# Earlier start of the hi/lo weight split in layer 0's second query chunk, with the conditioning-weight ring and schedule moved to match

A Trainium2 kernel in raw Bass, reviewed for correctness before it was run.

## The reference

~~~python
import jax, jax.numpy as jnp
from jax import lax
import numpy as np
D_MODEL = 2048
BATCH = 1
SEQ = 256
DEPTH = 2
POOL_WIDTH = D_MODEL // 2
POOL_WINDOWS = (2, 4, 8, 16)
POOL_GROUP = POOL_WIDTH // len(POOL_WINDOWS)
HEAD_DIM = 128
N_HEADS = (D_MODEL - POOL_WIDTH) // HEAD_DIM
N_KV = 2
GROUP_SIZE = N_HEADS // N_KV
ATT_WIDTH = N_HEADS * HEAD_DIM
KV_WIDTH = N_KV * HEAD_DIM
CMP_LEN = 32
CMP_STRIDE = 16
SLC_LEN = 64
SLC_TOPK = 16
WIN = 512
Q_BLOCK = 128
SLC_Q_CHUNK = 32
D_FF = -(-8 * D_MODEL // (3 * 256)) * 256
IN_COLS = POOL_WIDTH + ATT_WIDTH + 6 * KV_WIDTH + 3 * N_HEADS
NORM_EPS = 1e-6
NEG_INF = -1e30
FORCE_BONUS = 1e3
kernel_name = "hymba_pool_nsa_alibi_adaln_block"
def rmsnorm(x, g):
    x32 = x.astype(jnp.float32)
    y = x32 * lax.rsqrt(jnp.mean(x32 * x32, axis=-1, keepdims=True) + NORM_EPS)
    return (y * g.astype(jnp.float32)).astype(x.dtype)
def masked_softmax(s, mask):
    s = jnp.where(mask, s, NEG_INF)
    p = jax.nn.softmax(s, axis=-1)
    return jnp.where(mask, p, 0.0)
def alibi_slopes():
    sl = 2.0 ** (-8.0 * np.arange(1, N_HEADS + 1) / N_HEADS)
    return jnp.asarray(sl, jnp.float32).reshape(N_KV, GROUP_SIZE)
def split_points():
    sizes = [POOL_WIDTH, ATT_WIDTH] + [KV_WIDTH] * 6 + [3 * N_HEADS]
    return [int(v) for v in np.cumsum(sizes)[:-1]]
def pool_mixer(u, w_pool, pool_scale):
    B, T, _ = u.shape
    u32 = u.astype(jnp.float32)
    cs = jnp.pad(jnp.cumsum(u32, axis=1), ((0, 0), (1, 0), (0, 0)))
    t = np.arange(T)
    outs = []
    for gi, w in enumerate(POOL_WINDOWS):
        sl = slice(gi * POOL_GROUP, (gi + 1) * POOL_GROUP)
        c_g = cs[..., sl]
        lo = np.maximum(t + 1 - w, 0)
        cnt = jnp.asarray((t + 1 - lo).astype(np.float32))
        mean = (c_g[:, 1:] - c_g[:, lo]) / cnt[None, :, None]
        outs.append(mean - u32[..., sl])
    pooled = jnp.stack(outs, axis=2).astype(u.dtype)
    mixed = jnp.einsum('btgc,gcd->btgd', pooled, w_pool)
    return mixed.reshape(B, T, POOL_WIDTH) * pool_scale
def compress(k, pe, w1, w2):
    B, T, G, dh = k.shape
    n_cmp = (T - CMP_LEN) // CMP_STRIDE + 1
    idx = np.arange(n_cmp)[:, None] * CMP_STRIDE + np.arange(CMP_LEN)[None, :]
    blocks = k[:, idx] + pe[None, None, :, None, :]
    flat = blocks.transpose(0, 1, 3, 2, 4).reshape(B, n_cmp, G, CMP_LEN * dh)
    return jax.nn.silu(flat @ w1) @ w2
def nsa_mixer(q, kc, vc, ks, vs, kw, vw, gate_logits, q_gain, k_gain, pe_cmp, w_cmp1, w_cmp2):
    B, T = q.shape[:2]
    G, R, dh = N_KV, GROUP_SIZE, HEAD_DIM
    scale = dh ** -0.5
    slopes = alibi_slopes()
    qg = rmsnorm(q, q_gain).reshape(B, T, G, R, dh)
    t = np.arange(T)
    kcmp = rmsnorm(compress(kc, pe_cmp[0], w_cmp1[0], w_cmp2[0]), k_gain[0])
    vcmp = compress(vc, pe_cmp[1], w_cmp1[1], w_cmp2[1])
    n_cmp = kcmp.shape[1]
    end_pos = np.arange(n_cmp) * CMP_STRIDE + CMP_LEN - 1
    dist_c = (t[:, None] - end_pos[None, :]).astype(np.float32)
    s = jnp.einsum('btgrd,bcgd->bgrtc', qg, kcmp).astype(jnp.float32) * scale
    s = s - slopes[None, :, :, None, None] * jnp.asarray(dist_c)[None, None, None]
    p_cmp = masked_softmax(s, jnp.asarray(dist_c >= 0)[None, None, None])
    o_cmp = jnp.einsum('bgrtc,bcgd->btgrd', p_cmp.astype(vcmp.dtype), vcmp)
    n_slc = T // SLC_LEN
    n_sel = min(SLC_TOPK, n_slc)
    cst = np.arange(n_cmp) * CMP_STRIDE
    sst = np.arange(n_slc) * SLC_LEN
    overlap = ((cst[:, None] < sst[None, :] + SLC_LEN) & (cst[:, None] + CMP_LEN > sst[None, :]))
    imp = jnp.einsum('bgrtc,cs->bgts', p_cmp, jnp.asarray(overlap.astype(np.float32)))
    cur = t // SLC_LEN
    jb = np.arange(n_slc)
    valid = sst[None, :] <= t[:, None]
    forced = (jb[None, :] == 0) | (jb[None, :] == cur[:, None]) | (jb[None, :] == cur[:, None] - 1)
    score = jnp.where(jnp.asarray(valid), imp + FORCE_BONUS * jnp.asarray(forced.astype(np.float32)), NEG_INF)
    idx = lax.top_k(score, n_sel)[1]
    ks_n = rmsnorm(ks, k_gain[1])
    kblk = ks_n.reshape(B, n_slc, SLC_LEN, G, dh).transpose(0, 3, 1, 2, 4)
    vblk = vs.reshape(B, n_slc, SLC_LEN, G, dh).transpose(0, 3, 1, 2, 4)
    nq = T // SLC_Q_CHUNK
    q_ch = qg.reshape(B, nq, SLC_Q_CHUNK, G, R, dh).transpose(1, 0, 3, 2, 4, 5)
    idx_ch = idx.reshape(B, G, nq, SLC_Q_CHUNK, n_sel).transpose(2, 0, 1, 3, 4)
    t_ch = jnp.asarray(t.reshape(nq, SLC_Q_CHUNK).astype(np.int32))
    bi = jnp.arange(B)[:, None, None, None]
    gi = jnp.arange(G)[None, :, None, None]
    offs = jnp.arange(SLC_LEN, dtype=jnp.int32)
    def sel_chunk(args):
        qc, ic, tc = args
        ksel = kblk[bi, gi, ic].reshape(B, G, SLC_Q_CHUNK, n_sel * SLC_LEN, dh)
        vsel = vblk[bi, gi, ic].reshape(B, G, SLC_Q_CHUNK, n_sel * SLC_LEN, dh)
        pos = (ic[..., None] * SLC_LEN + offs).reshape(B, G, SLC_Q_CHUNK, n_sel * SLC_LEN)
        dist = tc[None, None, :, None] - pos
        sc = jnp.einsum('bgqrd,bgqkd->bgrqk', qc, ksel).astype(jnp.float32) * scale
        sc = sc - slopes[None, :, :, None, None] * dist[:, :, None].astype(jnp.float32)
        pr = masked_softmax(sc, (dist >= 0)[:, :, None])
        return jnp.einsum('bgrqk,bgqkd->bqgrd', pr.astype(vsel.dtype), vsel)
    o_slc = lax.map(sel_chunk, (q_ch, idx_ch, t_ch))
    o_slc = o_slc.transpose(1, 0, 2, 3, 4, 5).reshape(B, T, G, R, dh)
    kw_n = rmsnorm(kw, k_gain[2])
    nb = T // Q_BLOCK
    nwb = WIN // Q_BLOCK
    def band(a):
        ab = jnp.pad(a.reshape(B, nb, Q_BLOCK, G, dh), ((0, 0), (nwb, 0), (0, 0), (0, 0), (0, 0)))
        return jnp.concatenate([ab[:, i:i + nb] for i in range(nwb + 1)], axis=2)
    kband, vband = band(kw_n), band(vw)
    jq = np.arange(nb)
    kpos = (jq[:, None] - nwb) * Q_BLOCK + np.arange((nwb + 1) * Q_BLOCK)[None, :]
    tq = jq[:, None] * Q_BLOCK + np.arange(Q_BLOCK)[None, :]
    dist_w = tq[:, :, None] - kpos[:, None, :]
    mask_w = (dist_w >= 0) & (dist_w < WIN) & (kpos[:, None, :] >= 0)
    qw = qg.reshape(B, nb, Q_BLOCK, G, R, dh)
    sw = jnp.einsum('bjqgrd,bjkgd->bjgrqk', qw, kband).astype(jnp.float32) * scale
    sw = sw - slopes[None, None, :, :, None, None] * jnp.asarray(dist_w.astype(np.float32))[None, :, None, None]
    pw = masked_softmax(sw, jnp.asarray(mask_w)[None, :, None, None])
    o_win = jnp.einsum('bjgrqk,bjkgd->bjqgrd', pw.astype(vband.dtype), vband).reshape(B, T, G, R, dh)
    g = jax.nn.sigmoid(gate_logits.reshape(B, T, G, R, 3))
    o = g[..., 0:1] * o_cmp + g[..., 1:2] * o_slc + g[..., 2:3] * o_win
    return o.reshape(B, T, ATT_WIDTH)
def setup_inputs(seed: int = 0) -> dict:
    key = jax.random.key(seed)
    ks = jax.random.split(key, 17)
    f32 = jnp.float32
    nrm = lambda k, shape, s: jax.random.normal(k, shape, f32) * s
    L = DEPTH
    return {
        "x": nrm(ks[0], (BATCH, SEQ, D_MODEL), 1.0),
        "c": nrm(ks[1], (BATCH, D_MODEL), 1.0),
        "w_ada": nrm(ks[2], (L, D_MODEL, 6 * D_MODEL), 0.5 * D_MODEL ** -0.5),
        "b_ada": nrm(ks[3], (L, 6 * D_MODEL), 0.02),
        "norm_g": 1.0 + nrm(ks[4], (L, 2, D_MODEL), 0.05),
        "w_in": nrm(ks[5], (L, D_MODEL, IN_COLS), D_MODEL ** -0.5),
        "q_gain": 1.0 + nrm(ks[6], (L, HEAD_DIM), 0.05),
        "k_gain": 1.0 + nrm(ks[7], (L, 3, HEAD_DIM), 0.05),
        "pe_cmp": nrm(ks[8], (L, 2, CMP_LEN, HEAD_DIM), 0.5),
        "w_cmp1": nrm(ks[9], (L, 2, CMP_LEN * HEAD_DIM, HEAD_DIM), (CMP_LEN * HEAD_DIM) ** -0.5),
        "w_cmp2": nrm(ks[10], (L, 2, HEAD_DIM, HEAD_DIM), HEAD_DIM ** -0.5),
        "w_pool": nrm(ks[11], (L, len(POOL_WINDOWS), POOL_GROUP, POOL_GROUP), POOL_GROUP ** -0.5),
        "pool_scale": 1.0 + nrm(ks[12], (L, POOL_WIDTH), 0.05),
        "w_out": nrm(ks[13], (L, D_MODEL, D_MODEL), D_MODEL ** -0.5),
        "w_gate_up": nrm(ks[14], (L, D_MODEL, 2 * D_FF), D_MODEL ** -0.5),
        "w_down": nrm(ks[15], (L, D_FF, D_MODEL), D_FF ** -0.5),
    }
def reference(x, c, w_ada, b_ada, norm_g, w_in, q_gain, k_gain, pe_cmp, w_cmp1, w_cmp2,
              w_pool, pool_scale, w_out, w_gate_up, w_down):
    B, T, _ = x.shape
    cond = jax.nn.silu(c)
    pts = split_points()
    for l in range(DEPTH):
        mod = (cond @ w_ada[l] + b_ada[l])[:, None, :]
        sh1, sc1, g1, sh2, sc2, g2 = jnp.split(mod, 6, axis=-1)
        h = rmsnorm(x, norm_g[l, 0]) * (1.0 + sc1) + sh1
        proj = h @ w_in[l]
        u, q, kc, vc, ksl, vsl, kwn, vwn, gl = jnp.split(proj, pts, axis=-1)
        kv = lambda a: a.reshape(B, T, N_KV, HEAD_DIM)
        a_out = pool_mixer(u, w_pool[l], pool_scale[l])
        o_out = nsa_mixer(q.reshape(B, T, N_HEADS, HEAD_DIM), kv(kc), kv(vc), kv(ksl), kv(vsl),
                          kv(kwn), kv(vwn), gl, q_gain[l], k_gain[l], pe_cmp[l],
                          w_cmp1[l], w_cmp2[l])
        x = x + g1 * (jnp.concatenate([a_out, o_out], axis=-1) @ w_out[l])
        h2 = rmsnorm(x, norm_g[l, 1]) * (1.0 + sc2) + sh2
        gate, up = jnp.split(h2 @ w_gate_up[l], 2, axis=-1)
        x = x + g2 * ((jax.nn.silu(gate) * up) @ w_down[l])
    return x
_drawn_inputs = setup_inputs
def setup_inputs(seed=0):
    import zlib
    import numpy as np
    out = dict(_drawn_inputs(seed))
    spreads = {}
    factors = {'q_gain': 8.0, 'k_gain': 8.0, 'pool_scale': 4.175}
    for name, (base, spread) in spreads.items():
        noise = np.random.default_rng([zlib.crc32(name.encode()), seed]).standard_normal(out[name].shape)
        drawn = base * np.exp(spread * noise) if base else spread * noise
        out[name] = __import__('jax').numpy.asarray(drawn.astype(out[name].dtype))
    for name, factor in factors.items():
        out[name] = (out[name] * factor).astype(out[name].dtype)
    return out
~~~

## The kernel before

This version passed the check below.

Parts that the change does not touch are left out, as marked.

~~~python
from collections import namedtuple
from contextlib import ExitStack
import numpy as np
import concourse.bass as bass
from concourse import mybir
ALU = mybir.AluOpType
ACT = mybir.ActivationFunctionType
F32 = mybir.dt.float32
F32R = mybir.dt.float32r
I32 = mybir.dt.int32
X = mybir.AxisListType.X
P = 128
D, T, DEPTH = 2048, 256, 2
TOKS = T // P
KT = D // P
POOL, HEADS, KV, DH = 1024, 8, 2, 128
REP = HEADS // KV
POOL_WINDOWS = (2, 4, 8, 16)
PG = POOL // len(POOL_WINDOWS)
CMP_LEN, CMP_STRIDE = 32, 16
NC = (T - CMP_LEN) // CMP_STRIDE + 1
FF = 5632
EPS = 1e-6
FAR = -1e33
COLS = 512
FCH = 256
BLK = 32
ROOT_STEP = 0.703952253
ROOT_GROWN = (0.375 * ROOT_STEP ** 5) ** -2
T_KV, KV_CHUNKS = 0, 3
T_Q0, T_Q1 = (12, 15, 17, 18), (20, 22, 23, 25)
T_GL, T_CMP1, T_CMP2 = 13, (14, 16, 19, 21), 24
T_U0, T_POOL, T_PASS2, T_MLP = 26, (32, 37), 44, 52
T_U1 = (30, 31, 33, 34)
T_PASS1 = ((35, 36), (38, 39), (40, 41), (42, 43))
DIRECT = (13, 14, 16, 19, 21, 24, 32, 37)
PART_KT = 12
PARTS = 3
LAST_KT = FF // P - PARTS * PART_KT
PART_UP, LAST_UP = PART_KT // 2, LAST_KT // 2
PART_G, LAST_G = PART_KT // 4, LAST_KT // 4
PART_TILES = 4 * PART_UP + 4 * PART_G
LAST_TILES = 4 * LAST_UP + 4 * LAST_G
TILES = T_MLP + PARTS * PART_TILES + LAST_TILES
assert TILES % 4 == 0 and PART_TILES % 4 == 0 and FF % (2 * FCH) == 0
def half_of(t):
    return 2 * (t - sum(d < t for d in DIRECT))
def tile_cols(t):
    return BLK * KT if t == T_GL else 2 * DH if t == T_CMP2 else 1792 if t in T_POOL else 4 * COLS
UNSPLIT = half_of(T_U0)
RAW_AFTER = {1: 6, 2: 8, 3: 14, 12: 60}
HALVES = half_of(TILES)
PART_HALVES = 2 * PART_TILES
assert HALVES % 4 == 0
C_KV, C_Q, C_U, C_PASS1, C_PASS2, C_MLP = 0, 2, 4, 6, 10, 14
PART_CHUNKS = PART_UP + 4
CHUNKS = C_MLP + PARTS * PART_CHUNKS + LAST_UP + 4
assert CHUNKS % 2 == 0 and PART_CHUNKS % 2 == 0
STEP_PERIODS = (25, 26, 27, 28, 29, 30, 31, 33, 34, 35, 36, 38, 39, 40, 41, 42, 43, 44)
NSTEP = 16
SIDE, MID = 0, 1
POOLED_AT = (30, 31, 35, 36)
MIX_AT = (31, 33, 36, 38)
GATE_AT = (35, T_MLP + 24)
def done_before(o, ups, m):
    if o == 0 and m < 16:
        return {10: [0], 11: [1], 13: [2]}.get(m, [])
    return [m // 4 - 1] if m % 4 == 0 and 1 <= m // 4 <= ups else []
def turned_at(o, ups, m):
    return {12: [0, 1], 13: [2]}.get(m, []) if o == 0 and m < 16 else done_before(o, ups, m)
MEETS = ((0, 2), (1, 1), (1, 2))
def freed(layer, h):
    h0 = half_of(T_MLP) if h >= half_of(T_MLP) else 0
    i = h - h0
    if i < 8 and (h0 or layer):
        return 2 * h0 + (i - 3 if i < 4 else i + 1)
    return 2 * h - 6
def ordered(events):
    return {name: i for i, (_, _, name) in enumerate(sorted(events, key=lambda e: e[:2]))}
S_USE = ordered(
# ... lines 81 to 84 left out
M_USE = ordered(
# ... lines 86 to 88 left out
A_USE = ordered(
# ... lines 90 to 95 left out
B_USE = ordered(
# ... lines 97 to 100 left out
A_MLP, B_MLP = len(A_USE), len(B_USE)
# ... lines 102 to 106 left out
ADA_K = D // 2
ADA_RING, ADA_SLOTS = 3, 11
def ada_groups():
    groups = [AdaGroup(0, v, 2 * i, 2) for i in range(7) for v in (SH1, SC1)]
    groups += [AdaGroup(0, v, k, 1) for k in (KT - 2, KT - 1) for v in (SH1, SC1)]
    fours = [(0, G1, i) for i in range(4)]
    fours += [(0, v, i) for i in range(4) for v in (SH2, SC2)]
    fours += [(0, G2, i) for i in range(4)]
    fours += [(1, v, i) for i in range(4) for v in (SH1, SC1)]
    fours += [(1, v, i) for i in range(4) for v in (SH2, SC2)]
    fours += [(1, v, i) for v in (G1, G2) for i in range(4)]
    return groups + [AdaGroup(layer, v, 4 * i, 4) for layer, v, i in fours]
def ada_order():
    return [AdaHalf(g.layer, g.vec, g.first + f, a, i, a * g.n + f)
            for i, g in enumerate(ADA_GROUPS) for a in range(2) for f in range(g.n)]
ADA_GROUPS = ada_groups()
ADA = ada_order()
GROUP = 8
FIRST_HALVES = 8 * GROUP
assert len(ADA) == 2 * 6 * KT * DEPTH
ATT_SPLIT = [t for t in range(10, T_MLP) if t not in DIRECT]
ROOM = ({10: 3, 11: 2, 12: 5, 15: 5, 17: 4, 18: 4, 20: 2, 22: 2, 25: 2, 26: 4, 27: 1, 28: 2, 29: 4, 30: 3,
         31: 4, 33: 3, 34: 3, 35: 3, 36: 4, 38: 1, 39: 4, 40: 2, 41: 3, 42: 2, 43: 3, 44: 1, 45: 2, 47: 2, 49: 2} |
        {T_MLP + j: n for j, n in ((0, 1), (1, 1), (2, 2), (3, 2), (4, 1), (5, 2), (6, 2), (7, 2), (8, 1))},
        {4: 1, 5: 2, 6: 1, 7: 2, 8: 1, 9: 2, 10: 2, 11: 1, 12: 2, 15: 2, 17: 1, 18: 1, 20: 1, 22: 2, 23: 1, 26: 1, 27: 2,
         28: 2, 29: 2, 30: 2, 31: 1})
def ada_schedule():
    mlp = T_MLP + PART_TILES
    stages = [(0, ROOM[0], 12), (0, {T_MLP + j: 2 + (j in (12, 16)) for j in range(9, 24)}, 4),
              (0, {t: 1 + ((t - mlp) % 3 == 2 or t - mlp in (3, 6, 9, 12)) for t in range(mlp, TILES - 2)}, 16),
              (1, ROOM[1], 4),
              (1, {T_MLP + j: 2 - (j >= 7 and j % 2) for j in range(3, PART_TILES)}, 4)]
    sums, q = {}, FIRST_HALVES
    for layer, room, groups in stages:
        end = q + groups * GROUP
        for t in sorted(room):
            n = min(room[t], end - q)
            if n:
                sums[layer, t] = range(q, q + n)
            q += n
        assert q == end, "no room"
    assert q == len(ADA)
    return sums
ADA_SUMS = ada_schedule()
RING, LATE_RING, LATE_FROM = (0, 1, 2), (3, 4, 5, 7, 0, 1, 2, 6, 8), 45
FIRST_RING = (0, 1, 2, 9, 10)
EARLY_RINGS = ((25, FIRST_RING), (33, FIRST_RING + (11, 12, 13, 14)), (36, (0, 1, 2, 11, 12, 13, 14)),
               (41, (0, 1, 2, 7, 12, 14)), (44, (0, 1, 2, 7)))
def ada_ring(layer, t):
    if layer == 0 and t < LATE_FROM:
        return next(ring for to, ring in EARLY_RINGS if t <= to)
    return LATE_RING if layer == 0 else RING
def ada_slots():
    last, out = {}, []
    used, of = {}, ()
    rings = {q: ada_ring(layer, t) for (layer, t), qs in ADA_SUMS.items() for q in qs}
    for q in range(len(ADA)):
        if q < FIRST_HALVES:
            s = q % ADA_SLOTS
        else:
            if rings[q] is not of:
                for i, s in enumerate(rings[q]):
                    if s not in of or rings[q] is LATE_RING:
                        used[s] = q - 1 + (i + 1) / 16 - (2 * len(ADA) if rings[q] is LATE_RING else 0)
                of = rings[q]
            s = min(of, key=lambda s: used.get(s, -1))
            used[s] = q
        n, before = last.get(s, (0, None))
        out.append((s, n, before))
        last[s] = (n + 1, q)
        if q == FIRST_HALVES - 1:
            last = {s: (0, b) for s, (_, b) in last.items()}
    return out
ADA_SLOT = ada_slots()
ADA_NEXT = {before: q for q, (_, _, before) in enumerate(ADA_SLOT)}
GATE_FREE = max(q for q, (s, _, _) in enumerate(ADA_SLOT) if s in (9, 10)) + 1
X_SLOTS = ((11, 13), (12, 14))
X_AT = (40, 42, 44, 46)
X_FREE = [max(q for q, (s, _, _) in enumerate(ADA_SLOT) if s in slots) + 1 for slots in X_SLOTS]
NEW_AT = {t: [q for q, (s, n, before) in enumerate(ADA_SLOT) if q >= FIRST_HALVES and s in slots and (before is None or before < FIRST_HALVES)]
          for t, slots in ((26, (11, 12, 13, 14)), (38, (7,)), (43, (3, 4, 5)), (45, (6, 8)))}
ADA_LATE = min(q for (layer, t), qs in ADA_SUMS.items() if layer == 0 and t >= LATE_FROM for q in qs)
FREED_LATE = {12: (13, 14), 15: (16,), 18: (19,), 20: (21,), 23: (24,), 33: (32,), 38: (37,)}
assert sorted(t for ts in FREED_LATE.values() for t in ts) == sorted(DIRECT)
SCALE_GROUPS = [g for g in ADA_GROUPS if g.vec in (SC1, SC2)]
GATE_GROUPS = [g for g in ADA_GROUPS if g.vec in (G1, G2)]
CV = {"pool_scale": 0, "q_gain": 8, "k_gain": 9, "pe": 12}
CV_N = 76
NV_GAIN = 6 * KT * DEPTH
NV_N = NV_GAIN + 2 * KT * DEPTH
K_ID, K_ONE, K_DIST, K_CMP, K_SEEN = 0, 128, 256, 512, 512 + TOKS * NC
K_UP, K_DOWN = K_SEEN + 1, K_SEEN + 1 + HEADS
K_FOLD = K_DOWN + HEADS
K_OWN = K_FOLD + BLK
K_N = K_OWN + REP
CMP_ROWS = REP * NC
def constants():
    k = np.zeros((P, K_N), np.float32)
    k[:, K_ID:K_ID + P] = np.eye(P)
# ... lines 206 to 216 left out
    k[:, K_FOLD:K_FOLD + BLK] = np.tile(np.eye(BLK), (P // BLK, 1))
# ... lines 218 to 247 left out
def build(nc, x_in, x_turned, stream, w_ada, vec, vec_all, c_row, const, gate_row, out):
    ctx = ExitStack()
    with ctx:
        def sb(name, shape, dt=F32):
            return ctx.enter_context(nc.sbuf_tensor(name, shape, dt))
        def count(name, per_layer=0, per_part=0, start=0):
            return Count(ctx.enter_context(nc.semaphore(name)), per_layer, per_part, start)
# ... lines 255 to 298 left out
        ps = [ctx.enter_context(nc.psum_tensor(f"ps{b}", [P, 512], F32)) for b in range(8)]
# ... lines 300 to 314 left out
        lo_ready = count("lo_ready", HALVES, PART_HALVES)
        gemm_done = count("gemm_done", 2 * HALVES, 2 * PART_HALVES, 8)
        chunk_free = [count(f"chunk_free{b}", CHUNKS // 2, PART_CHUNKS // 2, 1) for b in range(4)]
        stage_ready = count("stage_ready", STAGES)
# ... lines 319 to 359 left out
        def _(sp):
# ... lines 361 to 364 left out
            def load(n):
# ... lines 366 to 368 left out
                if 4 <= n < 4 + T_Q0[0]:
                    sp.wait_ge(gemm_done.sem, gemm_done.start + 4 * (n - 3))
                elif n % TILES == T_CMP2 + 4:
                    sp.wait_ge(bank_m.full.sem, n // TILES * len(M_USE) + M_USE["cmp out"] + 1)
                elif n >= 4:
                    sp.wait_ge(raw_free[s].sem, n // 4)
                sp.dma_start(raw[s][:, 0:cols], flat[n, :, 0:cols]).then_inc(raw_landed[s].sem, 16)
            def spread_gate(layer, n):
# ... lines 377 to 403 left out
            sp.wait_ge(stored.sem, 80)
        @block.gpsimd
        def _(pool):
            for q, (s, _, before) in enumerate(ADA_SLOT[:FIRST_HALVES]):
                if before is not None:
                    pool.wait_ge(ada_summed.sem, before + 1)
                pool.dma_start(ada_buf[s], w_ada[q]).then_inc(ada_first[s].sem, 16)
            def load_ada(q):
                s, _, before = ADA_SLOT[q]
                if before is not None:
                    pool.wait_ge(ada_summed.sem, before + 1)
                pool.dma_start(ada_buf[s], w_ada[q]).then_inc(ada_landed[s].sem, 16)
            here = Place()
            for q in range(FIRST_HALVES, FIRST_HALVES + len(FIRST_RING)):
                load_ada(q)
            for layer in range(DEPTH):
                here.layer = layer
                for t in range(TILES):
                    if layer == 0 and t == T_U0:
                        pool.wait_ge(gemm_done.sem, gemm_done.start + 2 * UNSPLIT)
                        pool.wait_ge(h_ready.sem, 8)
                    if layer == 0 and t == 38:
                        pool.wait_ge(bank_s.full.sem, bank_s.full.at(here, S_USE["pooled 3"] + 1))
                    if layer == 0 and t == 43:
                        pool.wait_ge(bank_s.full.sem, bank_s.full.at(here, S_USE[f"scores {NSTEP - 1}"] + 1))
                    if layer == 0 and t == 45:
                        pool.wait_ge(bank_b.full.sem, bank_b.full.at(here, B_USE["heads 3"] + 1))
                    if layer == 0:
                        for q in NEW_AT.get(t, ()):
                            load_ada(q)
                    if layer == 0 and t in X_AT:
                        n = X_AT.index(t)
                        cols = slice(n * 512, (n + 1) * 512)
                        pool.wait_ge(x_updated.sem, x_updated.at(here, 2 * n + 2))
                        pool.dma_start(x[:, :, cols], x_in.rearrange("(q p) d -> p q d", p=P)[:, :, cols],
                                       accum_op=ALU.add).then_inc(x_added[n].sem, 16)
                    for q in ADA_SUMS.get((layer, t), ()):
                        if ADA_NEXT.get(q) is not None:
                            load_ada(ADA_NEXT[q])
        @block.tensor
        def _(pe):
# ... lines 445 to 454 left out
            def block_of(t, banks, rows, first, last, a, tok, within=None):
                s = (half_of(t) + a) % 4
                bank, free, value = banks[tok]
                if first and a == 0:
                    pe.wait_ge(free, value)
                for k in range(2):
# ... lines 461 to 467 left out
                    if a == 1 and tok == 0 and k == 0:
                        mm.then_inc(raw_free[t % 4].sem, 1)
                    pe.matmul(bank[:], xh, wlo[s][:, k, :], start=False, stop=False)
                    mm = pe.matmul(bank[:], xl, whi[s][:, k, :], start=False, stop=end)
                mm.then_inc(gemm_done.sem, 1)
            def split_ready(t, a):
                pe.wait_ge(hi_ready.sem, hi_ready.at(here, half_of(t) + a + 1))
                pe.wait_ge(lo_ready.sem, lo_ready.at(here, half_of(t) + a + 1))
            def tile(t, banks, rows, first, last, between=None, normed=None):
                passes = ((0, whi), (1, whi), (0, wlo)) if normed is None else ((0, whi), (0, wlo), (1, whi))
                for a in range(2):
                    if normed is not None:
                        pe.wait_ge(norm_hi.sem, norm_hi.at(here, normed + a + 1))
                    pe.wait_ge(hi_ready.sem, hi_ready.at(here, half_of(t) + a + 1))
                    s = (half_of(t) + a) % 4
                    if first and a == 0:
                        for _, free, value in banks:
                            pe.wait_ge(free, value)
                    for i, (low, w) in enumerate(passes):
                        if w is wlo:
                            pe.wait_ge(lo_ready.sem, lo_ready.at(here, half_of(t) + a + 1))
                        if low and normed is not None:
                            pe.wait_ge(h_ready.sem, h_ready.at(here, normed + a + 1))
                        for tok in range(TOKS):
                            for k in range(2):
# ... lines 493 to 495 left out
                                if w is wlo and (a, tok, k) == (1, 0, 0):
                                    mm.then_inc(raw_free[t % 4].sem, 1)
                            if i == 2:
                                mm.then_inc(gemm_done.sem, 1)
                    if a == 0 and between is not None:
                        between()
# ... lines 502 to 513 left out
            def first_pair(which, t, chunks):
                meet, split = meeting(here.layer, which)[0], 8 * (which - 1)
                for tok in range(TOKS):
                    for i in range(2):
                        for a in range(2):
                            if tok == 0:
                                split_ready(t + i, a)
                            if i == 0:
# ... lines 522 to 526 left out
                                else:
                                    pe.wait_ge(norm_hi.sem, norm_hi.at(here, split + a + 1))
                                s, cols = (half_of(t) + a) % 4, slice(tok * P, (tok + 1) * P)
                                for k in range(2):
                                    mm = pe.matmul(bank[:], h_hi[:, 2 * a + k, cols], whi[s][:, k, :],
                                                   start=(a == 0 and k == 0), stop=False)
                                    if (a, tok, k) == (1, 0, 0):
                                        mm.then_inc(raw_free[t % 4].sem, 1)
                                    pe.matmul(bank[:], h_hi[:, 2 * a + k, cols], wlo[s][:, k, :],
                                              start=False, stop=False)
# ... lines 537 to 540 left out
                                for k in range(2):
                                    mm = pe.matmul(bank[:], h_lo[:, 2 * a + k, cols], whi[s][:, k, :],
                                                   start=False, stop=False)
                                mm.then_inc(gemm_done.sem, 1)
                                continue
                            if (tok, i, a) == (0, 1, 1):
# ... lines 547 to 551 left out
            def unsplit(t, banks, g, between):
                loaded(t)
                for a in range(2):
                    for tok in range(TOKS):
# ... lines 556 to 563 left out
                        if a == 0 or g == 3:
                            mm.then_inc(gemm_done.sem, 1)
                        elif tok == 0:
                            mm.then_inc(gemm_done.sem, 2)
                        else:
                            mm.then_inc(raw_free[t % 4].sem, 1)
                    if a == 0:
                        between()
# ... lines 572 to 626 left out
            def first_chunks(chunks):
                steps = [(2 * p, 2 * p + 1) for p in range(7)] + [(KT - 2,), (KT - 1,)]
                for ks in steps:
                    for i, banks in enumerate(chunks):
# ... lines 631 to 635 left out
                        for tok in range(TOKS):
# ... lines 637 to 645 left out
                            if ks[-1] % 4 == 3:
                                mm.then_inc(gemm_done.sem, 3 if tok == 0 else 1)
                pe.wait_ge(h_ready.sem, 8)
            def stage_turn(bank, use, st, tok, n, stage=None):
# ... lines 650 to 685 left out
            def hidden(piece):
# ... lines 687 to 698 left out
                if piece < 3:
                    mm.then_inc(raw_free[t % 4].sem, 1)
                else:
                    mm.then_inc(bank_m.full.sem, 1)
# ... lines 703 to 843 left out
            def mlp_part(o, ups, groups, last=False):
# ... lines 845 to 874 left out
                if last:
                    last_pair(TILES - 2, chunk(c0 + ups + 3), (a_rows(0), a_rows(1)),
                              (here.layer + 1, 1) if here.layer < DEPTH - 1 else None)
            pe.sem_inc(gemm_done.sem, 8)
            for b in range(4):
                pe.sem_inc(chunk_free[b].sem, 1)
            for bank in (bank_s, bank_m, bank_a, bank_b):
                pe.sem_inc(bank.free.sem, 1)
            pe.sem_inc(bank_b.full.sem, 4)
            pe.sem_inc(bank_b.free.sem, 4)
            for s in range(4):
                pe.sem_inc(raw_free[s].sem, T_Q0[0] // 4)
            pe.wait_ge(ones_ready.sem, 1)
            pe.wait_ge(c_landed.sem, 32)
            for i in range(4):
                pe.matmul(ps[i][:], pooledT[0:1, 0, 0:P], (bufa, bufb)[i // 2][0:1, i % 2, :], start=True, stop=True)\
                    .then_inc(c_spread.sem, 1)
            pe.wait_ge(first_landed.sem, 16)
            pe.wait_ge(cond_ready.sem, 4)
            for layer in range(DEPTH):
                here.layer = layer
                chunks = (chunk(C_KV), chunk(C_KV + 1), window_chunk("kv"))
                if layer == 0:
                    first_squares()
                    first_chunks(chunks)
                else:
                    norm(1, T_KV, chunks)
                for i, t in enumerate((*T_Q0, *T_Q1)):
                    if t == 23:
                        hidden_fold()
                        stage_turn(bank_a, A_USE["q 0"], ST_Q0, 0, 4)
                        stage_turn(bank_b, B_USE["q 0"], ST_Q0 + 1, 1, 4)
                    attention_side(t)
                    g = i % 4
                    if layer == 0:
                        unsplit(t, chunk(C_Q + i // 4), g, lambda t=t: middle(t))
                    else:
                        tile(t, chunk(C_Q + i // 4), h_rows(g), g == 0, g == 3, lambda t=t: middle(t))
                    if t == 12:
                        gate_logits()
                        kv_turn(1)
                        hidden(0)
                    if t == 15:
                        kv_turn(2)
                        hidden(1)
                    if t == 18:
                        hidden(2)
                    if t == 20:
                        hidden(3)
                for i, t in enumerate((*range(T_U0, T_U0 + 4), *T_U1)):
                    if t == 27:
                        kcmp_turn()
                    attention_side(t)
# ... lines 928 to 959 left out
        def _(act):
            here = Place()
            def split_hi(t, a):
                h = half_of(t) + a
                if a == 0:
                    act.wait_ge(raw_landed[t % 4].sem, raw_landed[t % 4].at(here, 16 * (t // 4 + 1)))
                if here.layer or h >= UNSPLIT + 4:
                    act.wait_ge(gemm_done.sem, gemm_done.at(here, freed(here.layer, h) if here.part is None else 2 * h - 6))
                act.activation(whi[h % 4][:].rearrange("p k c -> p (k c)"),
                               raw[t % 4][:, a * 1024:(a + 1) * 1024], ACT.Copy).then_inc(hi_ready.sem, 1)
            def chunk_done(t, tok):
                act.wait_ge(gemm_done.sem, gemm_done.at(here, 2 * half_of(t) + 2 + tok + 1))
            def square_heads(bank, to, tok, n, scratch):
                for i in range(n):
# ... lines 974 to 990 left out
            def copy_window():
                for tok, bank in enumerate((bank_s, bank_m)):
                    chunk_done(11, tok)
                    b = chunk_bank(C_KV + 1, tok)
                    act.wait_ge(chunk_free[b].sem, chunk_free[b].at(here, (C_KV + 1) // 2 + 1))
                    act.sem_inc(bank.full.sem, 1)
                    square_heads(bank.tile, ss_win, tok, KV, pooledT[:, tok])
                    act.activation(qT[:, tok, 4:6].rearrange("p h t -> p (h t)"), bank.tile[:, 0:256], ACT.Copy)
# ... lines 999 to 1060 left out
            def first_norm():
# ... lines 1062 to 1067 left out
                for p in range(8):
                    act.wait_ge(first_staged.sem, p // 2 + 1)
                    for k in (2 * p, 2 * p + 1):
                        if k % 2 == 0 or k == KT - 1:
                            act.wait_ge(scale_ready.sem, p + 1 + k % 2)
                        act.activation(xT[:, k, :], xT[:, k, :], ACT.Identity, bias=mod[:, 0, k:k + 1],
                                       scale=mod[:, 1, k:k + 1]).then_inc(first_h.sem, 1)
                    act.wait_ge(first_h.sem, 2 * p + 2)
                    act.activation(h_hi[:, 2 * p:2 * p + 2, :].rearrange("p k t -> p (k t)"),
                                   xT[:, 2 * p:2 * p + 2, :].rearrange("p k t -> p (k t)"), ACT.Copy)\
                        .then_inc(norm_hi.sem, 1)
                act.sem_inc(norm_staged.sem, 8)
                act.sem_inc(hi_ready.sem, UNSPLIT)
            def take_gate(t):
                if t not in GATE_AT:
# ... lines 1083 to 1117 left out
            def mixed(i):
                act.wait_ge(bank_a.full.sem, bank_a.full.at(here, A_USE[f"mix {i}"] + 1))
                if i % 2 == 1:
                    act.sem_inc(raw_free[T_POOL[i // 2] % 4].sem, 1)
                for d in range(2):
                    k = 2 * i + d
# ... lines 1124 to 1126 left out
            def period(t, nxt):
# ... lines 1128 to 1138 left out
                if t == 15:
                    act.wait_ge(bank_s.full.sem, bank_s.full.at(here, S_USE["logits"] + 1))
                    act.sem_inc(raw_free[T_GL % 4].sem, 1)
                    act.wait_ge(blocks_ready.sem, blocks_ready.at(here, 2))
                    act.activation(uc[:, 2 * P:4 * P], bank_s.tile[:, 0:T], ACT.Copy).then_inc(bank_s.free.sem, 1)
# ... lines 1144 to 1151 left out
                if t == 20:
                    copy_chunk(T_Q0[3], C_Q, lambda tok: bufb[:, tok, :],
                               lambda tok: qT[:, tok, 4:8].rearrange("p h t -> p (h t)"))
                    if here.layer == 0:
                        act.sem_inc(raw_free[T_Q0[3] % 4].sem, 1)
                if t == 22:
                    act.wait_ge(bank_m.full.sem, bank_m.full.at(here, M_USE["hidden"] + 1))
                    act.sem_inc(raw_free[T_CMP1[3] % 4].sem, 1)
                    take(bank_m, M_USE["hidden"], uc[:, 0:2 * P], bank_m.tile[:, 0:2 * P])
                if t == 23:
                    act.wait_ge(bank_m.full.sem, bank_m.full.at(here, M_USE["hidden turned"] + 1))
                    act.activation(hid[:].rearrange("p i n -> p (i n)"), bank_m.tile[:, 0:2 * BLK], ACT.Exp, scale=-1.0)\
                        .then_inc(hid_exp.sem, 1)
                    take_queries(0, ((bank_a, A_USE), (bank_b, B_USE)))
                if t == 27:
                    take(bank_a, A_USE["kcmp"], kcT[:, :, 0:NC],
                         bank_a.tile[:, 0:KV * P].rearrange("p (g c) -> p g c", g=KV)[:, :, 0:NC],
                         cv[:, CV["k_gain"]:CV["k_gain"] + 1])
                if t == 26:
                    copy_chunk(25, C_Q + 1, lambda tok: bufb[:, tok, :], lambda tok: uc[:, tok * 512:(tok + 1) * 512])
                    if here.layer == 0:
                        act.sem_inc(raw_free[T_Q1[3] % 4].sem, 1)
                if 1 <= m <= NSTEP:
                    n = m - 1
                    nk = step_of(n)[4]
                    take(bank_a, A_USE[f"probs {n}"], pT[:, n % 2, 0:2 * nk], bank_a.tile[:, 0:2 * nk])
                if t == 30:
                    copy_chunk(29, C_U, lambda tok: uc[:, tok * 512:(tok + 1) * 512])
                if t == 35:
                    copy_chunk(34, C_U + 1, lambda tok: uc[:, tok * 512:(tok + 1) * 512])
                for u in range(4):
                    if t == STEP_PERIODS[4 * u + 5]:
                        heads_to_rows(u)
                if nxt is not None:
                    split_hi(nxt, 0)
                if 0 <= m < NSTEP:
                    exp(m)
                if nxt is not None:
                    split_hi(nxt, 1)
                if 0 <= m < NSTEP:
                    weigh(m)
# ... lines 1193 to 1223 left out
            def take_cmp():
                act.wait_ge(bank_m.full.sem, bank_m.full.at(here, M_USE["cmp out"] + 1))
                act.sem_inc(raw_free[T_CMP2 % 4].sem, 1)
                for g in range(KV):
                    act.activation(pooledT[0:NC, 0, g * DH:(g + 1) * DH], bank_m.tile[0:NC, g * DH:(g + 1) * DH],
# ... lines 1229 to 1248 left out
            def mlp_part(o, ups, groups, last):
                t0, c0 = T_MLP + o * PART_TILES, C_MLP + o * PART_CHUNKS
                tiles = 4 * (ups + groups)
                def silu(k):
                    if k == 0 and o > 0:
                        act.wait_ge(x_updated.sem, x_updated.at(here, 16 + 8 * o))
                    for tok in range(TOKS):
# ... lines 1256 to 1260 left out
                        if o == 0 and k == 2:
                            bank = (bank_s, bank_m)[tok].tile
                            act.sem_inc((bank_s, bank_m)[tok].full.sem, 1)
                        act.activation(bufa[:, k % 2, tok * 256:(tok + 1) * 256], bank[:, 0:256], ACT.Silu)\
                            .then_inc(silu_done.sem, 1)
# ... lines 1266 to 1282 left out
                        split_hi(t0 + m + 1, 1)
                    for k in turned_at(o, ups, m):
                        rows(k)
                    take_gate(t0 + here.value(m, 0, PART_TILES))
            for i, part in enumerate((bufa, bufb)):
                act.dma_start(part[0:1].rearrange("p a b -> p (a b)"), c_row[:, i * ADA_K:(i + 1) * ADA_K])\
                    .then_inc(c_landed.sem, 16)
            for i in range(4):
                act.wait_ge(c_spread.sem, i + 1)
                act.activation(cond[:, i * 512:(i + 1) * 512], ps[i][:], ACT.Silu).then_inc(cond_ready.sem, 1)
            for layer in range(DEPTH):
                here.layer = layer
                if layer == 0:
                    first_norm()
                else:
                    norm(1, 0)
                act.dma_start(cv[:], vec[layer]).then_inc(cv_landed.sem, 16)
                for t, nxt in zip(ATT_SPLIT, ATT_SPLIT[1:]):
                    period(t, nxt if layer or nxt >= T_U0 else None)
                norm(2, T_MLP)
                mlp_part(0, PART_UP, PART_G, False)
                for part in range(PARTS - 1):
                    here.part = part
                    mlp_part(1, PART_UP, PART_G, False)
                here.part = None
                mlp_part(PARTS, LAST_UP, LAST_G, True)
        @block.vector
        def _(dve):
            here = Place()
            steps = [0]
            def step():
                steps[0] += 1
                return steps[0]
            def split_lo(t, a):
                h = half_of(t) + a
                dve.wait_ge(hi_ready.sem, hi_ready.at(here, h + 1))
                dve.tensor_tensor(wlo[h % 4][:].rearrange("p k c -> p (k c)"),
# ... lines 1320 to 1391 left out
            def last_times(tok, t, c, place):
                b = chunk_bank(c, tok)
                dve.wait_ge(gemm_done.sem, gemm_done.at(place, 2 * half_of(t) + 4 * tok))
                if tok == 0:
                    dve.wait_ge(x_updated.sem, x_updated.at(place, 14 if c < C_MLP else x_updated.per_layer - 2))
# ... lines 1397 to 1620 left out
            def into_x(m, t, c, n, buf):
                if m in (0, 8):
                    dve.wait_ge(gate_landed.sem, 16 * (2 * here.layer + (m == 8) + 1))
                if here.layer == 0 and m < 4:
                    if m % 2 == 0:
                        dve.wait_ge(ada_summed.sem, X_FREE[m // 2])
                    for tok in range(TOKS):
                        b = chunk_bank(c, tok)
                        dve.wait_ge(gemm_done.sem, gemm_done.at(here, 2 * half_of(t) + 2 + tok + 1))
                        dve.tensor_tensor(x[:, tok, n * 512:(n + 1) * 512], ps[b][:], gate[:, n * 512:(n + 1) * 512],
                                          ALU.mult).then_inc(chunk_free[b].sem, 1)
# ... lines 1632 to 1636 left out
                for tok in range(TOKS):
                    b = chunk_bank(c, tok)
                    dve.wait_ge(gemm_done.sem, gemm_done.at(here, 2 * half_of(t) + 2 + tok + 1))
                    if m > 0:
                        dve.wait_ge(x_updated.sem, x_updated.at(here, 2 * m - 1 + tok))
# ... lines 1642 to 1650 left out
            def conditioning(t):
                ada_sums(ADA_SUMS.get((here.layer, t), ()))
            def period(t, nxt):
                m = STEP_PERIODS.index(t) if t in STEP_PERIODS else -1
                if 0 <= m < NSTEP:
# ... lines 1656 to 1659 left out
                if nxt is not None:
                    split_lo(nxt, 0)
                if t == 28:
                    cmp_scale(0)
                if t == 30:
                    cmp_scale(1)
                if 0 <= m < NSTEP:
                    scale(m)
                if nxt is not None:
                    split_lo(nxt, 1)
                if t == 11:
                    dve.wait_ge(cv_landed.sem, cv_landed.at(here, 16))
# ... lines 1672 to 1705 left out
            def mlp_part(o, ups, groups, last):
                t0, c0 = T_MLP + o * PART_TILES, C_MLP + o * PART_CHUNKS
                tiles = 4 * (ups + groups)
                def times_up(k):
# ... lines 1710 to 1712 left out
                    for tok in range(TOKS):
                        dve.wait_ge(silu_done.sem, silu_done.at(here, 12 * o + 2 * k + tok + 1))
                        b = chunk_bank(c0 + k, tok)
                        if o == 0 and k == 2:
# ... lines 1717 to 1720 left out
                            dve.wait_ge(bank.free.sem, bank.free.at(here, use["up 2"] + 1))
                            dve.sem_inc(chunk_free[b].sem, 1)
                            continue
                        dve.tensor_tensor(bufb[:, k % 2, tok * 256:(tok + 1) * 256],
# ... lines 1725 to 1750 left out
                    down(3)
                elif here.layer == DEPTH - 1:
                    for tok in range(TOKS):
                        last_times(tok, TILES - 1, CHUNKS - 1, here)
                        last_plus(tok, CHUNKS - 1, here)
            dve.memset(vcmp[:], 0.0)
            dve.memset(pc_rows[:], 0.0)
            dve.memset(pooledT[0:1, 0, 0:P], 1.0).then_inc(ones_ready.sem, 1)
            dve.wait_ge(cond_ready.sem, 4)
            dve.wait_ge(nv_landed.sem, 16)
            dve.wait_ge(first_landed.sem, 16)
            for layer in range(DEPTH):
                here.layer = layer
                if layer == 0:
                    first_norm()
                else:
                    norm(1, 0)
                for t, nxt in zip(ATT_SPLIT, ATT_SPLIT[1:]):
                    period(t, nxt if layer or nxt >= T_U0 else None)
                norm(2, T_MLP)
                mlp_part(0, PART_UP, PART_G, False)
                for part in range(PARTS - 1):
                    here.part = part
                    mlp_part(1, PART_UP, PART_G, False)
                here.part = None
                mlp_part(PARTS, LAST_UP, LAST_G, True)
def layer_stream(w_in, w_cmp1, w_cmp2, w_pool, w_out, w_gate_up, w_down, pool_m):
    out = np.zeros((TILES, P, 4 * COLS), np.float32)
    place = iter([t for t in range(TILES) if t not in DIRECT])
    def put(w, kts, cols):
        block = w.reshape(-1, P, w.shape[1])
        out[next(place)].reshape(P, 4, COLS)[:] = block[kts][:, :, cols].transpose(1, 0, 2)
    def chunk(w, first, kts):
        for g in range(0, len(kts), 4):
            put(w, kts[g:g + 4], np.arange(first, first + COLS))
    def in_turn(first_chunks):
        for g in range(4):
# ... lines 1788 to 1821 left out
def kernel(x, c, w_ada, b_ada, norm_g, w_in, q_gain, k_gain, pe_cmp, w_cmp1, w_cmp2, w_pool, pool_scale,
# ... lines 1823 to 1844 left out
    args = [nc.dram_tensor(n, a.shape, mybir.dt.from_np(a.dtype), kind="ExternalInput").ap()
            for n, a in arrays.items()]
    out = nc.dram_tensor("out", (T, D), F32, kind="ExternalOutput").ap()
    gate_row = nc.dram_tensor("gate_row", (2 * DEPTH, D), F32, kind="Internal").ap()
# ... lines 1849 to 1852 left out
~~~

## The change

In layer 0 the early projection tiles run as plain fp32 matmuls on the raw weights, and later tiles use the three-pass fp32r hi/lo split. The change moves the boundary from `T_U0` (tile 26) to `T_Q1[1]` (tile 22), so tiles 22, 23 and 25 use the faster split path. The fp32 activations are then dead after tile 20. Their four slots (11 to 14) therefore join the adaLN weight ring at tile 22 instead of 26, and a few conditioning sums move to later periods to make room for the extra split work.

~~~diff
--- before.py
+++ after.py
@@ -46,9 +46,10 @@
 def half_of(t):
     return 2 * (t - sum(d < t for d in DIRECT))
 def tile_cols(t):
     return BLK * KT if t == T_GL else 2 * DH if t == T_CMP2 else 1792 if t in T_POOL else 4 * COLS
-UNSPLIT = half_of(T_U0)
+T_SPLIT = T_Q1[1]
+UNSPLIT = half_of(T_SPLIT)
 RAW_AFTER = {1: 6, 2: 8, 3: 14, 12: 60}
 HALVES = half_of(TILES)
 PART_HALVES = 2 * PART_TILES
 assert HALVES % 4 == 0
@@ -124,10 +125,10 @@
 GROUP = 8
 FIRST_HALVES = 8 * GROUP
 assert len(ADA) == 2 * 6 * KT * DEPTH
 ATT_SPLIT = [t for t in range(10, T_MLP) if t not in DIRECT]
-ROOM = ({10: 3, 11: 2, 12: 5, 15: 5, 17: 4, 18: 4, 20: 2, 22: 2, 25: 2, 26: 4, 27: 1, 28: 2, 29: 4, 30: 3,
-         31: 4, 33: 3, 34: 3, 35: 3, 36: 4, 38: 1, 39: 4, 40: 2, 41: 3, 42: 2, 43: 3, 44: 1, 45: 2, 47: 2, 49: 2} |
+ROOM = ({10: 3, 11: 2, 12: 5, 15: 5, 17: 4, 18: 4, 20: 1, 22: 1, 25: 2, 26: 3, 27: 1, 28: 3, 29: 4, 30: 3,
+         31: 4, 33: 4, 34: 3, 35: 3, 36: 5, 38: 1, 39: 4, 40: 2, 41: 3, 42: 2, 43: 3, 44: 1, 45: 2, 47: 2, 49: 2} |
         {T_MLP + j: n for j, n in ((0, 1), (1, 1), (2, 2), (3, 2), (4, 1), (5, 2), (6, 2), (7, 2), (8, 1))},
         {4: 1, 5: 2, 6: 1, 7: 2, 8: 1, 9: 2, 10: 2, 11: 1, 12: 2, 15: 2, 17: 1, 18: 1, 20: 1, 22: 2, 23: 1, 26: 1, 27: 2,
          28: 2, 29: 2, 30: 2, 31: 1})
 def ada_schedule():
@@ -149,9 +150,9 @@
     return sums
 ADA_SUMS = ada_schedule()
 RING, LATE_RING, LATE_FROM = (0, 1, 2), (3, 4, 5, 7, 0, 1, 2, 6, 8), 45
 FIRST_RING = (0, 1, 2, 9, 10)
-EARLY_RINGS = ((25, FIRST_RING), (33, FIRST_RING + (11, 12, 13, 14)), (36, (0, 1, 2, 11, 12, 13, 14)),
+EARLY_RINGS = ((20, FIRST_RING), (33, FIRST_RING + (11, 12, 13, 14)), (36, (0, 1, 2, 11, 12, 13, 14)),
                (41, (0, 1, 2, 7, 12, 14)), (44, (0, 1, 2, 7)))
 def ada_ring(layer, t):
     if layer == 0 and t < LATE_FROM:
         return next(ring for to, ring in EARLY_RINGS if t <= to)
@@ -183,9 +184,9 @@
 X_SLOTS = ((11, 13), (12, 14))
 X_AT = (40, 42, 44, 46)
 X_FREE = [max(q for q, (s, _, _) in enumerate(ADA_SLOT) if s in slots) + 1 for slots in X_SLOTS]
 NEW_AT = {t: [q for q, (s, n, before) in enumerate(ADA_SLOT) if q >= FIRST_HALVES and s in slots and (before is None or before < FIRST_HALVES)]
-          for t, slots in ((26, (11, 12, 13, 14)), (38, (7,)), (43, (3, 4, 5)), (45, (6, 8)))}
+          for t, slots in ((22, (11, 12, 13, 14)), (38, (7,)), (43, (3, 4, 5)), (45, (6, 8)))}
 ADA_LATE = min(q for (layer, t), qs in ADA_SUMS.items() if layer == 0 and t >= LATE_FROM for q in qs)
 FREED_LATE = {12: (13, 14), 15: (16,), 18: (19,), 20: (21,), 23: (24,), 33: (32,), 38: (37,)}
 assert sorted(t for ts in FREED_LATE.values() for t in ts) == sorted(DIRECT)
 SCALE_GROUPS = [g for g in ADA_GROUPS if g.vec in (SC1, SC2)]
@@ -418,10 +419,10 @@
                 load_ada(q)
             for layer in range(DEPTH):
                 here.layer = layer
                 for t in range(TILES):
-                    if layer == 0 and t == T_U0:
-                        pool.wait_ge(gemm_done.sem, gemm_done.start + 2 * UNSPLIT)
+                    if layer == 0 and t == T_SPLIT:
+                        pool.wait_ge(raw_free[T_Q1[0] % 4].sem, T_Q1[0] // 4 + 1)
                         pool.wait_ge(h_ready.sem, 8)
                     if layer == 0 and t == 38:
                         pool.wait_ge(bank_s.full.sem, bank_s.full.at(here, S_USE["pooled 3"] + 1))
                     if layer == 0 and t == 43:
@@ -905,9 +906,9 @@
                         stage_turn(bank_a, A_USE["q 0"], ST_Q0, 0, 4)
                         stage_turn(bank_b, B_USE["q 0"], ST_Q0 + 1, 1, 4)
                     attention_side(t)
                     g = i % 4
-                    if layer == 0:
+                    if layer == 0 and t < T_SPLIT:
                         unsplit(t, chunk(C_Q + i // 4), g, lambda t=t: middle(t))
                     else:
                         tile(t, chunk(C_Q + i // 4), h_rows(g), g == 0, g == 3, lambda t=t: middle(t))
                     if t == 12:
@@ -1168,10 +1169,8 @@
                          bank_a.tile[:, 0:KV * P].rearrange("p (g c) -> p g c", g=KV)[:, :, 0:NC],
                          cv[:, CV["k_gain"]:CV["k_gain"] + 1])
                 if t == 26:
                     copy_chunk(25, C_Q + 1, lambda tok: bufb[:, tok, :], lambda tok: uc[:, tok * 512:(tok + 1) * 512])
-                    if here.layer == 0:
-                        act.sem_inc(raw_free[T_Q1[3] % 4].sem, 1)
                 if 1 <= m <= NSTEP:
                     n = m - 1
                     nk = step_of(n)[4]
                     take(bank_a, A_USE[f"probs {n}"], pT[:, n % 2, 0:2 * nk], bank_a.tile[:, 0:2 * nk])
@@ -1297,9 +1296,9 @@
                 else:
                     norm(1, 0)
                 act.dma_start(cv[:], vec[layer]).then_inc(cv_landed.sem, 16)
                 for t, nxt in zip(ATT_SPLIT, ATT_SPLIT[1:]):
-                    period(t, nxt if layer or nxt >= T_U0 else None)
+                    period(t, nxt if layer or nxt >= T_SPLIT else None)
                 norm(2, T_MLP)
                 mlp_part(0, PART_UP, PART_G, False)
                 for part in range(PARTS - 1):
                     here.part = part
@@ -1765,9 +1764,9 @@
                     first_norm()
                 else:
                     norm(1, 0)
                 for t, nxt in zip(ATT_SPLIT, ATT_SPLIT[1:]):
-                    period(t, nxt if layer or nxt >= T_U0 else None)
+                    period(t, nxt if layer or nxt >= T_SPLIT else None)
                 norm(2, T_MLP)
                 mlp_part(0, PART_UP, PART_G, False)
                 for part in range(PARTS - 1):
                     here.part = part
~~~

## The check

The check is the build for the chip, then a run in the instruction-level simulator with its race detector on. The run must end, and the outputs must be finite and agree with the reference within bounds. The ways it can end:

A. it passes
B. a data race: two accesses to the same memory (SBUF, PSUM or DRAM) that nothing orders, a PSUM bank conflict among them
C. a semaphore race: a wait that different increments can meet, or an increment or clear that is not ordered with a wait and can change what the wait sees
D. deadlock or hang: instructions wait on each other for ever, whether the build finds the cycle, the simulator stops, or the run times out
E. NaN or inf turns up in an output or on the way
F. wrong values: finite, but they differ from the reference by more than the check allows
G. a read of memory that was never written or still holds another tile's data, or an access out of bounds
H. the build refuses the kernel: no space, an operand or instruction that the hardware rules do not allow, or a check of the builder such as low-precision accumulation
I. the chip stops the program with an error

## The review, before the run

**Half numbering.** Five DIRECT tiles precede 22, so `half_of(22)` = 34 and `UNSPLIT` falls from 40 to 34. ACT credits `hi_ready` with `UNSPLIT`; `split_hi(22, 0)` makes it 35, which is the value `tile` waits for. The matching `lo_ready` credit is in a hidden line and must use the same name.

Halves 34 to 37 land in `whi[2], [3], [0], [1]`, all first uses, and `h >= UNSPLIT + 4` skips their wait. Half 38 waits for 2·38−6 = 70, the end of half 34. UNSPLIT no longer being a multiple of four does no harm.

**gemm_done.** Unsplit tile 20 (g=0) gives 1+1+2 and `tile` gives four single increments, so every tile still adds 4. `chunk_done(25, tok)` waits for 79 and 80, which are the third-pass increments of tokens 0 and 1.

**raw_free.** `tile` increments it once, on the first `wlo` matmul of a=1, after both splits have read `raw`.
- Tile 25 now gets this from PE, and the ACT increment at t == 26 is removed, so there is no double count.
- Tile 18 is still unsplit with g=3 and keeps its ACT increment.
- Slot 1: ACT's increment for tile 21 precedes PE's for tile 25 through load 25, `raw_landed` and `hi_ready`.

**Reuse of the fp32 activations.** Slots 11 to 14 take over that storage. `gemm_done` reaches 68 before tile 20's last token-1 matmul, because token 0 carries +2, so the old style of wait would be too weak. The new wait is on `raw_free[0]` ≥ 20//4+1 = 6. The start gives 3, then tiles 12, 16 and 20 add one each, all on PE. The sixth is on tile 20's last matmul. ACT's increment for tile 24 is ordered later. `h_ready` ≥ 8 covers the DVE reads.

**Mixed accumulation.** Tile 20 opens the PSUM group with fp32 matmuls; tiles 22 to 25 add fp32r products with `first` false, and tile 25 closes it. Layer 1 runs the same chunk through `tile`, so layout and K order agree. `h_hi` and `h_lo` are complete, since PE waits for `h_ready` in `first_chunks`.

**Deadlock.** ACT period 20 releases tile 18's raw slot before `split_hi(22)`, so load 22 can proceed. Load 25 needs ACT's period 22 increment, which precedes `split_hi(25)` in period 23. Otherwise the order is layer 1's.

**Ring.** The new ROOM[0] still totals 96, and 60 sums are done by t=36 as before.
- t=20 takes q87 and t=22 takes q88 (slot 10). q93 to q96 open slots 11 to 14, which is exactly NEW_AT[22]; q93 is first needed at t=26.
- Slots 9 and 10 end at q110, so GATE_FREE is 111, met in period 33 as before.
- G1 finishes at q95, now t=28, still before GATE_AT 35.
- X_FREE becomes [121, 133]. q120 is summed at t=36 and q132 at t=41, where the old last q was 130 at t=40. `into_x(2)` needs tile 41, and the ring permits slots 12 and 14 through t=41, so it should run in period 42.
- Late ring: q140 is still the first at t=45. Predecessors 136 to 139 are released at t=43 and 44, ahead of their successors' sums.

**Numerics.** Only the lo·lo product is dropped, the same precision already used for these tiles in layer 1. All four selection blocks are chosen, so no top-k choice can flip.

**Least trusted.** The hidden position of `into_x(2)` relative to `conditioning(41)`, since X_FREE[1] moved one period later. Next is any hidden layer-0 scratch use of `whi` or `wlo` before tile 26. Layer 1 uses both buffers throughout these periods, and the early ring slots all appear to sit elsewhere.

Chances: A 80%, B 5%, C 3%, D 5%, E 1%, F 3%, G 1%, H 1%, I 1%.

Forecast: A

## The result

The version passed the check.

## An earlier try

An earlier version of this change failed with a data race:

~~~text
RaceCondition: Single-core race (core 0)
WRITE(x_sb) without proper synchronization with prior op READ(x_sb) which is PE instruction #237, but this WRITE is only synchronized with PE instructions through #236. The current op is SDMA packets on SWDGE queue 0 (qPoolDynamic) engines 0,1,2,3,4,5,6,7,8,9,10,11,12,13,14,15 (#93 on engine 0).
Prior Instruction I-1921 :  PE Matmult out=[dt.float32@ps3_set:[[512, 128], [1, 512]]] in=[dt.float32@raw0_set+1024:[[2048, 128], [1, 512]], dt.float32@x_sb_set+640:[[4096, 128], [1, 128]]] start_tensor_calc=False stop_tensor_calc=False tile_size=(128, 128) tile_position=(0, 0) 
Current Instruction I-1001 :  PL DMACopy wait:S[h_ready]>=8 out=[dt.float32@x_sb_set:[[4096, 128], [1, 1024]]] in=[dt.float32@w_ada_set+12189696:[[1024, 128], [1, 1024]]] queue=qPoolDynamic mode=Copy oob_is_err=True cce_op=AluOpType.bypass single_packet=False ant_dge_precooked=False  update:S[ada_landed11]+=16
~~~

From that version to this one:

~~~diff
--- before.py
+++ after.py
@@ -415,19 +415,19 @@
                     pool.wait_ge(ada_summed.sem, before + 1)
                 pool.dma_start(ada_buf[s], w_ada[q]).then_inc(ada_landed[s].sem, 16)
             here = Place()
             for q in range(FIRST_HALVES, FIRST_HALVES + len(FIRST_RING)):
                 load_ada(q)
             for layer in range(DEPTH):
                 here.layer = layer
                 for t in range(TILES):
                     if layer == 0 and t == T_SPLIT:
-                        pool.wait_ge(gemm_done.sem, gemm_done.start + 2 * UNSPLIT)
+                        pool.wait_ge(raw_free[T_Q1[0] % 4].sem, T_Q1[0] // 4 + 1)
                         pool.wait_ge(h_ready.sem, 8)
                     if layer == 0 and t == 38:
                         pool.wait_ge(bank_s.full.sem, bank_s.full.at(here, S_USE["pooled 3"] + 1))
                     if layer == 0 and t == 43:
                         pool.wait_ge(bank_s.full.sem, bank_s.full.at(here, S_USE[f"scores {NSTEP - 1}"] + 1))
                     if layer == 0 and t == 45:
                         pool.wait_ge(bank_b.full.sem, bank_b.full.at(here, B_USE["heads 3"] + 1))
                     if layer == 0:
                         for q in NEW_AT.get(t, ()):
~~~

## Which parts matter

Each of these was run through the same check:

- the change without its part at lines 422 to 909 (from `if layer == 0 and t == T_U0:`) of the kernel before: failed with a data race ("RaceCondition: Single-core race (core 0) / WRITE(raw2) without proper synchronization with prior op READ(raw2) which is DVE instruction #255, but this WRITE is only synchronized with DVE instructions through #204. The current op is SDMA packets on HWDGE queue of SP (qSPDynamicHW) engines 0,1,2,3,4,5,6,7,8,9,10,11,12,13,14,15 (#29 on engine 0). / Prior Instruction I-16250 : DVE TensorTensor wait:S[hi_ready]>=35 out=[dt.float32r@w_lo2_set:[[1024, 128], [1, 1024]]] in=[dt.float32@raw2_set:[[2048, 128], [1, 1024]], dt.float32@w_hi2_set:[[1024, 128], [1, 1024")
- the change without its part at lines 1172 to 1173 (from `if here.layer == 0:`) of the kernel before: failed with a data race ("RaceCondition: Single-core race (core 0) / WRITE(raw1) without proper synchronization with prior op READ(raw1) which is DVE instruction #333, but this WRITE is only synchronized with DVE instructions through #332. The current op is SDMA packets on HWDGE queue of SP (qSPDynamicHW) engines 0,1,2,3,4,5,6,7,8,9,10,11,12,13,14,15 (#36 on engine 0). / Prior Instruction I-16439 : DVE TensorTensor wait:S[hi_ready]>=47 out=[dt.float32r@w_lo2_set:[[1024, 128], [1, 1024]]] in=[dt.float32@raw1_set:[[2048, 128], [1, 1024]], dt.float32@w_hi2_set:[[1024, 128], [1, 1024")

## Why

**The fp32 activations under slots 11 to 14.** The riskiest place is the Pool load that overwrites `x_sb` while PE may still read it. The earlier try decides it.

- That version kept `pool.wait_ge(gemm_done.sem, gemm_done.start + 2 * UNSPLIT)`, which becomes `start` + 68. Tile 20 has g = 0, so in `unsplit` its a = 1 pass adds 2 on token 0. Token 1 gives its signal to `raw_free` instead.
- The count of 68 is therefore met before token 1 has run. The reported read is `x_sb_set+640` with `raw0_set+1024`. With 256 tokens per K block, 640 is K block 2, token 1, and 1024 is the third 512-column block of raw slot 0 (20 % 4). That is a = 1, k = 0 of tile 20.
- The writer's source offset 12189696 is 93 × 131072, so it is q93 going into slot 11.
- At the old boundary the last unsplit tile was 25, with g = 3. There both tokens count into `gemm_done`, so the same form was enough.

The passing version waits for `raw_free[T_Q1[0] % 4]` at 20//4 + 1 = 6. The semaphore starts at 3, and tiles 12, 16 and 20 each add one on PE, the last on token 1 of a = 1. Tile 24's increment cannot come early, because load 24 itself waits for 6.

**Producer and consumer of the split must move together.** With lines 422 to 909 left as before, PE runs tile 22 through `unsplit` while ACT and DVE still split it. `unsplit` frees `raw` without waiting for the splits. The run raced on `raw2` against a DVE read with `hi_ready>=35`, which is half 34, the first half of tile 22. By the code, the next writer of that slot is load 26. In the passing version `tile` frees the slot on the first `wlo` matmul of a = 1, after it has waited for `lo_ready`.

**One release per tile.** Tile 25's slot is now freed by `tile`, so ACT's increment at t == 26 had to go. With it kept, `raw_free[1]` is 3 plus tiles 13, 17, 21 and 25, plus the extra one, which is 8. Load 33 waits for 33//4 = 8 and no longer needs tile 29. The run raced on `raw1` against the read with `hi_ready>=47`. That is half 46, the first half of tile 29.

**Progress.** Load 22 waits for `raw_free[2]` at 5: 3, plus tile 14, plus tile 18. ACT's increment for tile 18 stands in the `if t == 20` block, ahead of `split_hi(nxt, 0)` with `nxt` = 22 in the same period. ACT therefore releases the slot before it waits for the data. The reverse order would make ACT wait on itself (not run).

**Ring and schedule.** q88 takes slot 10, and q93 to q96 open slots 11 to 14 at tile 22. The tool message agrees for q93. `ROOM`, `EARLY_RINGS` and `NEW_AT` were never left out separately, so which of those edits is needed is not settled.

The first partial run reverted the Pool wait and the PE branch together, so it does not separate them. The pass shows that the hidden `lo_ready` credit and the place of `into_x(2)` work, but not how they are written. It also shows no numeric margin for tiles 22, 23 and 25 on the split path.

## On a chip

The pass leaves open whether tiles 22, 23 and 25 run faster on a chip and how close the float32r products are there; nothing shown measures either. The new loads at tile 22 are issued from GpSimd, and the Trainium skill's page "SBUF — State Buffer" says that its descriptor writing is held off while VectorE runs in a 2-port mode, so they may land late; nothing shown says whether the simulator models this.

## The review in hindsight

The forecast was right. The deciding step was: "`gemm_done` reaches 68 before tile 20's last token-1 matmul, because token 0 carries +2, so the old style of wait would be too weak." That is exactly the race that the earlier try reported. The review then counted the replacement to 6 and stated, without giving the reason, that ACT's increment for tile 24 is ordered later.

The line on tile 25, "so there is no double count", is borne out by the run that kept ACT's increment. The ring count that put q93 first into slot 11 agrees with the tool's source offset.

One step was thin. The deadlock paragraph counts two loads and then says "Otherwise the order is layer 1's." Layer 0 has the `NEW_AT` Pool loads and the early rings, which layer 1 lacks, so layer 1 is not a full model. The review named the position of `into_x(2)` as its least trusted place, which was fair because that line is left out above.

## What to carry to other kernels

When a phase boundary moves, re-derive each wait stated as a total: check that the instruction which brings the count to that total is the last read of the buffer to be reused or is ordered to complete after it, whichever order the increments arrive in. An increment of 2 on an earlier instruction can make a total look complete too soon. When work moves from one path to another, move its producer, its consumer and its buffer release together, and count one release per use. A single surplus release can let a later load overwrite data that is still being read.
